# A change to a kernel

A Trainium2 kernel in raw Bass. Each change is traced through the code before it is run; then its result is given, and at the end why.

## The inputs

From the reference program:

~~~python
D_MODEL = 1024
BATCH = 1
SEQ = 512
DEPTH = 1
N_META = 16
BLOCK = 128
META_PAD = BLOCK - N_META
HEAD_DIM = 64
SB_HEADS = (D_MODEL // 2) // HEAD_DIM
RWKV_HEADS = (D_MODEL // 2) // HEAD_DIM
SB_WIDTH = SB_HEADS * HEAD_DIM
RWKV_WIDTH = RWKV_HEADS * HEAD_DIM
MIX_WIDTH = SB_WIDTH + RWKV_WIDTH
D_FF = 2816
W_LORA = 32
A_LORA = 32
G_LORA = 96
N_RWKV_COLS = 3 * RWKV_WIDTH + W_LORA + A_LORA + G_LORA
IN_COLS = 3 * SB_WIDTH + N_RWKV_COLS
RMS_EPS = 1e-6
LNX_EPS = 64e-5
GRID_W = 64
A_HEADS = 4
B_HEADS = 8
NA_ROWS_MAX = 8
NA_COLS = 16
C_HEADS = 8
C_KV_HEADS = 2
WINDOW = 128
T5_BUCKETS = 32
T5_MAX_DIST = 128
N_BRANCH = 3
BRANCH_W = 512
A_COLS = 3 * A_HEADS * 2 * HEAD_DIM
B_COLS = 3 * B_HEADS * HEAD_DIM
C_COLS = (C_HEADS + 2 * C_KV_HEADS) * HEAD_DIM
IN_COLS_2 = A_COLS + B_COLS + C_COLS
EPS = 1e-6
NEG = -1e30
_drawn_inputs = setup_inputs
def setup_inputs(seed=0):
    out = dict(first_inputs(seed))
    for name, value in second_inputs(seed + 1).items():
        if name != "x":
            out[name + "_2"] = value
    return out
def setup_inputs(seed=0):
    import zlib
    import numpy as np
    out = dict(_drawn_inputs(seed))
    spreads = {}
    factors = {'ffn1_norm': 4.651,
     'mix_norm': 2.909,
     'rwkv_w_up': 3.522,
     'rwkv_k_k': 20.167,
     'rwkv_k_a': 2.77,
     'rwkv_lnx_w': 21.291,
     'rwkv_lnx_b': 21.362,
     'ffn2_norm': 6.824,
     'lambda_q2_2': 4.614,
     'lambda_k2_2': 175.288,
     'subln_gain_2': 2.885,
     'sink_logits_2': 66.333,
     'norm_ffn2_2': 3.049}
    for name, (base, spread) in spreads.items():
        noise = np.random.default_rng([zlib.crc32(name.encode()), seed]).standard_normal(out[name].shape)
        drawn = base * np.exp(spread * noise) if base else spread * noise
        out[name] = __import__('jax').numpy.asarray(drawn.astype(out[name].dtype))
    for name, factor in factors.items():
        out[name] = (out[name] * factor).astype(out[name].dtype)
    return out
~~~

## The kernel

This version passes the check below. Parts that the changes do not touch are left out, as marked.

~~~python
import itertools
import math
from contextlib import ExitStack
import numpy as np
import concourse.bass as bass
from concourse import mybir
F32 = mybir.dt.float32
F32R = mybir.dt.float32r
ALU = mybir.AluOpType
ACT = mybir.ActivationFunctionType
AX = mybir.AxisListType
D = 1024
DT = D // 128
NM, SEQ = 16, 512
L = NM + SEQ
HALF = L // 2
DFF = 2816
FT = DFF // 128
HD = 64
EPS = 1e-6
# ... lines 21 to 23 left out
CH = 64
# ... lines 25 to 27 left out
FULL, REAL = "all tokens", "real tokens"
# ... lines 29 to 31 left out
FRONT = CH - NM
LP = FRONT + L
VECS = {}
def _vec_columns():
    at = 0
# ... lines 37 to 41 left out
        VECS[name] = at
        at += n
    return at
NVEC = _vec_columns()
# ... lines 46 to 49 left out
CHUNK = {name: C_CHUNK + 64 * i for i, name in enumerate(
# ... lines 51 to 119 left out
SEMAPHORES = (
    ["load", "cst", "eps", "small", "gate_up", "rows", "stored"]
    + [f"x{k}" for k in range(DT)] + [f"w_in{i}" for i in range(NR)]
    + ["w_hi", "w_lo", "w_used",
# ... lines 124 to 128 left out
       "ends", "chi", "rho", "bonus", "guard", "rec", "kk", "kappa", "kap", "beta",
       "cleared", "scored", "nb", "xc", "fscored", "turned", "bcv", "t1", "tu", "xv", "vh",
       "lt", "half", "pm", "corner", "ks", "rs", "solved", "sa", "updated", "outs", "grown", "state", "yb",
       "y_hi", "y_lo",        "rowc", "lam",
              "hank0", "hank1", "rpb0", "rpb1", "rpb2", "bias",
       "v_moved", "v_turn", "a_min", "a_sink", "a_sq", "f_scl"])
GOES_ON = {"m1": ("lora", 8), "m2": ("knorm", 4), "gated": ("rkb", 4), "a_z": ("sb_z", 24),
           "a_turn": ("sb_turn", 32), "a_val": ("sb_val", 4), "brow": ("xv", 9), "mean": ("sig", 4), "csq": ("asig", 4),
           "sdev": ("ksq", 4), "a_exp": ("sb_keep", 24), "a_sexp": ("tanh", 2), "a_pt": ("sb_pt", 32),
           "vr_root": ("dinv", 4), "g_sig": ("bcv", 18), "m_hi": ("vh", 9),
           "yh": ("kroot", 4), "cen": ("kn", 4), "srec": ("lw", 4), "nt1": ("ran", 4), "nt2": ("am", 4),
           "fin": ("kp", 4), "a_sum": ("sb_scan", 8), "vr_sum": ("sb_diff", 8),
# ... lines 141 to 146 stand in the diff
        self.engine, self.sems, self.passed = engine, sems, {}
    def wait_ge(self, name, value):
        if value > self.passed.get(name, 0):
            self.passed[name] = value
            self.engine.wait_ge(self.sems[name], value + GOES_ON.get(name, ("", 0))[1])
def taken_in_turn(takes, slots):
    at = {}
# ... lines 154 to 160 stand in the diff
ROWS_OF_GRID = "all tokens, halves of whole rows"
DOWN = list(range(0, DFF, SLOT))
def mixer_units():
    units = [("a", h, i) for h in range(4) for i in range(4)]
    for p in range(4):
        units += [("b", p, g) for g in range(4)]
        if p == 0:
            units.append(("root", 0, 0))
        elif p < 3:
# ... lines 170 to 239 left out
def build(nc, dram, out):
    ctx = ExitStack()
    with ctx:
        S = {name: ctx.enter_context(nc.semaphore("s_" + name)) for name in SEMAPHORES}
        S.update({name: S[old] for name, (old, _) in GOES_ON.items()})
        base = -(-nc.sbuf_base // 32) * 32
        total_cols = (nc.sbuf_usable_end - base) // 4
        names = set()
        def place(name, at, *shape, dtype=F32):
            n = -(-int(np.prod(shape)) // 8) * 8
            assert at % 8 == 0 and at + n <= total_cols, (name, at, n, total_cols)
            while name in names:
                name += "_"
            names.add(name)
            t = nc.alloc_sbuf_tensor_at(name, [128, *shape], dtype, offset=base + 4 * at)
            return t[tuple(slice(None) for _ in range(len(shape) + 1))], at + n
        X, at = place("X", 0, DT, L)
        WR, at = place("WR", at, NR, SLOT)
        WH, at = place("WH", at, NSPLIT, SLOT, dtype=F32R)
        WL, at = place("WL", at, NSPLIT, SLOT, dtype=F32R)
        CST, at = place("CST", at, NCONST)
        VEC, at = place("VEC", at, NVEC)
        RT, at = place("RT", at, L)
        TMP, at = place("TMP", at, 4, L)
        SM, at = place("SM", at, 64)
        ENDS, at = place("ENDS", at, 4, 1 + SEQ // CH)
        EPSV = SM[:, 62:64]
        RCOL = SM[:, 56:61]
        AT_N = at
# ... lines 269 to 277 stand in the diff
        QK, at = place("QK", KEEP, 8, L)
        V, at = place("V", at, 5, 512)
        AT_RKV = at
        GAP = AT_RKV - KEEP
        CHANNELS, at = place("CHANNELS", KEEP, GAP + 12 * LP)
        RKV = CHANNELS[:, GAP:].rearrange("p (a n) -> p a n", a=12)
        WA, at = place("WA", at, L)
        XG, AFTER_XG = place("XG", at, L)
        RAW, _ = place("RAW", AFTER_XG, 2, L + 1)
        LORA, _ = place("LORA", AFTER_XG + 4 * L, 2, 512)
        KEEPS, at = place("KEEPS", AT_N, 4, 1344)
        PROD, at = place("PROD", at, 1344)
        RENEW, at = place("RENEW", at, 1344)
        assert at <= FREE
        AFTER, _ = place("AFTER", AFTER_XG, 1792)
        TURNED = [TMP.rearrange("p a n -> p (a n)")[:, 0:1792], AFTER]
        KAPPA, BETA = (CHANNELS[:, 4 * LP * i:4 * LP * (i + 1)].rearrange("p (a n) -> p a n", a=4) for i in range(2))
        LORA_G, at = place("LORA_G", KEEP + 8 * LP, 512)
        ST, at = place("ST", at, 2, 4, HD)
# ... lines 297 to 299 left out
        DEC, at = place("DEC", AT_N, 4, L)
        T, at = place("T", at, 2, 6, L)
# ... lines 302 to 322 left out
        at = chunk_home(0, AT_N, None)
        at = chunk_home(1, at, None)
        at = chunk_home(2, at, 0)
        assert at <= FREE
        at = chunk_home(3, AFTER_BONUS, 768)
        assert at <= (total_cols - L) // 8 * 8
        RS, SA = (flat_tmp[:, 1536 + 256 * i:1792 + 256 * i].rearrange("p (a n) -> p a n", a=4) for i in range(2))
        STT, _ = place("STT", KEEP + 8 * LP + 1024, 4, HD)
        CEN, at = place("CEN", AFTER_BONUS, 2, L)
        SQ2, at = place("SQ2", at, 2, L)
        MEAN, at = place("MEAN", at, 2, L)
        YHI, _ = place("YHI", KEEP, DT, L, dtype=F32R)
        YLO, _ = place("YLO", AT_RKV, DT, L, dtype=F32R)
        QK2, at = place("QK2", FREE, 22, L)
        VA, at = place("VA", at, 5, 512)
        VB, at = place("VB", at, 5, 512)
        VC, AFTER_V = place("VC", at, 5, 128)
        ROWS, at = place("ROWS", AFTER_V, 2, NREL)
        HOT, at = place("HOT", at, NREL)
        TAB, at = place("TAB", at, 12)
        WIN, at = place("WIN", at, NREL)
        YL, at = place("YL", AFTER_V, 12, SEQ, dtype=F32R)
        VT, _ = place("VT", AFTER_V + 8 * SEQ - 64, 4, L)
        OA, _ = place("OA", AFTER_V + 8 * SEQ, 16, 128)
        VMB, at = place("VMB", at, 6, 128)
        STAT, at = place("STAT", at, 6, 5, 2)
        NSINK, at = place("NSINK", at, NH)
        NORMS, at = place("NORMS", at, 4, 16)
        SQUARED, at = place("SQUARED", at, 128)
        assert at <= total_cols
        flat = TMP.rearrange("p a n -> p (a n)")
        VBO = flat[:, 0:1536].rearrange("p (a n) -> p a n", a=3)
        YH, at = place("YH", FREE, 12, SEQ, dtype=F32R)
        MH, at = place("MH", at, DT, SEQ, dtype=F32R)
        ML, at = place("ML", at, DT, SEQ, dtype=F32R)
        assert at <= AFTER_V
        P, at = place("P", AT_N, 6, L)
        PT, at = place("PT", at, 2, 896)
        HANK, at = place("HANK", at, 2, 912)
        BIAS, at = place("BIAS", at, 3, 544)
        assert at <= FREE
        SINK = SM[:, 8:16]
        def cst(name, rows=128, cols=128):
            return CST[0:rows, CONSTS[name]:CONSTS[name] + cols]
        def vec(name, i=0, lo=0, hi=128):
            return VEC[lo:hi, VECS[name] + i:VECS[name] + i + 1]
        def pcols(pair, R, lo=0, hi=128):
# ... lines 370 to 376 left out
        def spans(pair, R):
            if R is FULL:
                return [(PS[:, 2 * pair + a, 0:HALF], a * HALF, (a + 1) * HALF) for a in range(2)]
            if R is ROWS_OF_GRID:
                return [(PS[:, 2 * pair, 0:272], 0, 272), (PS[:, 2 * pair + 1, NM:272], 272, L)]
            return [(PS[:, 2 * pair, 0:SEQ], NM, L)]
        plan = weight_plan(dram)
        U = unit_places(dram)
        scale = HD ** -0.5
        def ffn_takes(f):
            s = FFN[f][5]
            takes = []
            for m in range(FT):
# ... lines 390 to 395 stand in the diff
            first = [(("head", sem, 0), (sem, 1)), (("root", root), ("rt", ROOTS[root]))]
            return first + [(("head", sem, i), (sem, i + 1)) for i in range(1, 8)]
        def qk2_made(i):
# ... lines 399 to 401 left out
        pair_of = taken_in_turn(
            ffn_takes(0) + heads_takes(1, "qk") + value_takes("in_v", 5, "v_out")
            + [(("shift", i), ("sh_raw", i + 1)) for i in range(14)], 4)
        takes = []
        for g in range(2):
            for c in (2 * g, 2 * g + 1):
                takes += [(("lora", c, 0), ("sig", c + 1)), (("lora", c, 1), ("asig", c + 1))]
            takes += [(("ss", c), ("kroot", c + 1)) for c in (2 * g, 2 * g + 1)]
            takes += [(("bs", c), ("bonus", c + 1)) for c in (2 * g, 2 * g + 1)]
        pair_of.update(taken_in_turn(takes, 4))
        takes = []
        for g in range(2):
# ... lines 414 to 420 stand in the diff
        takes += [(("b_t", x), ("v_out2", 13)) for x in range(4)]
        takes += [(("head", "qk2", i), qk2_made(i)) for i in range(21, 26)] + value_takes("c_v", 18, "v_out2")
        takes += [(("lam",), ("lam", 3))]
        pair_of.update(taken_in_turn(takes, 4))
        takes = []
        for i in range(3 * DT):
            takes += [(("g_gate", i), ("g_scaled", i + 1)), (("g_branch", i), ("g_prod", i + 1))]
        takes += [(("w_out_2", m), ("w_added", DT + m + 1)) for m in range(DT)]
        takes += ffn_takes(3) + [(("root", 7), ("rt", ROOTS[7]))]
        pair_of.update(taken_in_turn(takes, 4))
        def ffn_tmp(f):
            return [(("h", f, m), ("h_lo", FT * f + m + 1)) for m in range(FT)]
# ... lines 433 to 439 stand in the diff
                      (("g", m, 2), ("m_lo", m + 1))]
        takes += square_tmp(6) + ffn_tmp(3) + square_tmp(7)
        tmp_of = taken_in_turn(takes, 4)
# ... lines 443 to 459 left out
        def pe_product(e, q, pair_name, parts, halves, R, done, ready=None):
# ... lines 461 to 463 left out
            for name, n in parts:
# ... lines 465 to 478 left out
                last.then_inc(S[done], 1)
        def norm_halves(k):
            return NHI[:, k, :], NLO[:, k, :]
        def tiles_in(R):
            return [(i, a, n) for i, (a, n) in enumerate(TOK) if R is FULL or i > 0]
        def pe_root(e, q, s, R):
            pair, free = pair_of["root", s]
            q.wait_ge("acc", 7 * s + 7)
# ... lines 487 to 490 left out
            last.then_inc(S["rsum"], 1)
        def pe_spread(e, q, s, R):
            pair, _ = pair_of["root", s]
            q.wait_ge("inv", s + 1)
# ... lines 495 to 498 left out
            last.then_inc(S["spread"], 1)
        def act_root(e, q, s, R):
            pair, _ = pair_of["root", s]
            first = tiles_in(R)[0][0]
            q.wait_ge("eps", 2)
            q.wait_ge("rsum", s + 1)
            e.activation(RCOL[:, first:5], PS[:, 2 * pair + 1, HALF + first:HALF + 5], ACT.Sqrt, bias=EPSV[:, 0:1],
                         scale=1.0 / D).then_inc(S["root"], 1)
        def act_spread(e, q, s, R):
            pair, _ = pair_of["root", s]
            q.wait_ge("spread", s + 1)
            e.activation(RT[:, NM:L], PS[:, 2 * pair, 0:SEQ], ACT.Copy).then_inc(S["rt"], 1)
            if R is FULL:
                e.activation(RT[:, 0:NM], PS[:, 2 * pair + 1, 0:NM], ACT.Copy).then_inc(S["rt"], 1)
        def dve_root(e, q, s, R):
            first = tiles_in(R)[0][0]
            q.wait_ge("root", s + 1)
            e.reciprocal(RCOL[:, first:5], RCOL[:, first:5]).then_inc(S["inv"], 1)
        def act_split(e, q, i):
            if i < len(plan):
# ... lines 519 to 521 left out
                e.activation(WH[:, i % NSPLIT, 0:w], WR[:, i % NR, 0:w], ACT.Copy).then_inc(S["w_hi"], 1)
        def dve_split(e, q, i):
            if i < len(plan):
                w = plan[i][1].shape[1]
                q.wait_ge("w_hi", i + 1)
                e.tensor_tensor(WL[:, i % NSPLIT, 0:w], WR[:, i % NR, 0:w],
                                WH[:, i % NSPLIT, 0:w].bitcast(F32), ALU.subtract).then_inc(S["w_lo"], 1)
        def act_square(e, q, s, k, R):
            if k == 0:
                q.wait_ge("rsum", s)
                e.activation(tcols(ACC, R), tcols(X[:, 0, :], R), ACT.Square).then_inc(S["sq"], 1)
            else:
                slot, free = tmp_of["sq", s, k]
                q.wait_ge(*free)
                e.activation(tcols(TMP[:, slot, :], R), tcols(X[:, k, :], R), ACT.Square).then_inc(S["sq"], 1)
        def pool_squares(e, q, s, R):
            for k in range(1, DT):
                slot, _ = tmp_of["sq", s, k]
                q.wait_ge("sq", DT * s + k + 1)
                q.wait_ge("acc", 7 * s + k - 1)
                e.tensor_tensor(tcols(ACC, R), tcols(ACC, R), tcols(TMP[:, slot, :], R),
                                ALU.add).then_inc(S["acc"], 1)
        def act_gained(e, q, gain, k, R):
            hi, x = tcols(NHI[:, k, :], R), tcols(X[:, k, :], R)
            e.activation(hi, x, ACT.Copy, scale=vec(gain, k)).then_inc(S["n_hi"], 1)
        def dve_gained(e, q, ng, gain, k, R):
            hi, lo, x = (tcols(t[:, k, :], R) for t in (NHI, NLO, X))
# ... lines 549 to 563 stand in the diff
                           lambda k: (HH[:, k, :], HL[:, k, :]), R, "w_used",
                           (lambda k: ("h_lo", FT * f + k + 1)) if m == 0 else None)
        def act_ffn(e, q, f, after):
            R, gate, up, down, ng, s = FFN[f]
            for m in range(FT):
# ... lines 569 to 579 stand in the diff
                e.activation(tcols(HH[:, m, :], R), tt, ACT.Copy).then_inc(S["h_hi"], 1)
            for m in range(DT):
                for a in DOWN:
                    act_split(e, q, U[down, m, a] + 2)
                q.wait_ge("added", DT * f + m + 1)
                after(m)
        def dve_ffn(e, q, f, after):
            R, gate, up, down, ng, s = FFN[f]
            for m in range(FT):
                slot, free = tmp_of["h", f, m]
# ... lines 590 to 596 stand in the diff
                q.wait_ge("rt", ROOTS[s])
                q.wait_ge(*free)
                e.tensor_tensor(tt, pcols(pair_of["gate", f, m][0], R), tcols(RT, R),
                                ALU.mult).then_inc(S["scaled"], 1)
                q.wait_ge("silu", done)
                q.wait_ge("w_used", U[up, m] + 1)
                e.tensor_tensor(tt, tt, pcols(pair_of["up", f, m][0], R), ALU.mult).then_inc(S["h1"], 1)
                q.wait_ge("h1", done)
                e.tensor_tensor(tt, tt, tcols(RT, R), ALU.mult).then_inc(S["h2"], 1)
# ... lines 606 to 615 stand in the diff
        def pe_final(e, q, s):
            pe_root(e, q, s, REAL)
            pe_spread(e, q, s, REAL)
        def dve_final(e, q, s, gain):
            dve_root(e, q, s, REAL)
            q.wait_ge("rt", ROOTS[s])
            for k in range(DT):
                e.scalar_tensor_tensor(out=X[:, k, NM:L], in0=X[:, k, NM:L], scalar=vec(gain, k), in1=RT[:, NM:L],
                                       op0=ALU.mult, op1=ALU.mult).then_inc(S["normed"], 1)
        def pe_values(e, q, name, cols):
            per = SLOT // cols
            taken = [pair_of[name, x] for x in range(3)]
# ... lines 628 to 642 left out
        def act_values(e, q, name, cols, dst, s, done):
# ... lines 644 to 647 left out
            q.wait_ge("rt", ROOTS[s])
            for t, (a, n) in enumerate(TOK):
                pair, _ = pair_of[name, t // 2]
                e.activation(dst[0:n, t, :], PS[0:n, 2 * pair + t % 2, 0:cols], ACT.Copy,
                             scale=RCOL[0:n, t:t + 1]).then_inc(S[done], 1)
        def dve_head(e, q, name, sem, i, dst, by, s):
            q.wait_ge("w_used", U[name] + 1)
            q.wait_ge("rt", ROOTS[s])
            e.scalar_tensor_tensor(out=tcols(dst, FULL), in0=pcols(pair_of["head", sem, i][0], FULL), scalar=by,
                                   in1=tcols(RT, FULL), op0=ALU.mult, op1=ALU.mult).then_inc(S[sem], 1)
        def dve_grid_head(e, q, name, i, at, by):
            pair, _ = pair_of["head", "qk2", i]
            q.wait_ge("w_used", U[name] + 1)
            q.wait_ge("rt", ROOTS[5])
# ... lines 662 to 688 left out
        def dve_project_1(e, q):
# ... lines 690 to 699 left out
            for i, name in enumerate(shift_1):
                dve_split(e, q, U[name] + 2)
                if i < 12:
                    rows, mu, dst = 128, vec("mu", i), RKV[:, i, FRONT:LP]
                elif i == 12:
                    rows, mu, dst = 64, vec("mu_wa", 0, 0, 64), WA[0:64, :]
                else:
                    rows, mu, dst = 96, vec("mu_g", 0, 0, 96), XG[0:96, :]
# ... lines 708 to 710 left out
                e.tensor_tensor(v2(RAW[0:rows, r, 1:L + 1]), pcols(pair_of["shift", i][0], FULL, 0, rows),
                                tcols(RT[0:rows, :], FULL), ALU.mult).then_inc(S["sh_raw"], 1)
# ... lines 713 to 715 left out
                e.tensor_tensor(TMP[0:rows, slot, :], RAW[0:rows, r, 0:L], RAW[0:rows, r, 1:L + 1],
                                ALU.subtract).then_inc(S["sh_diff"], 1)
                q.wait_ge("sh_diff", i + 1)
                e.scalar_tensor_tensor(out=dst, in0=TMP[0:rows, slot, :], scalar=mu, in1=RAW[0:rows, r, 1:L + 1],
                                       op0=ALU.mult, op1=ALU.add).then_inc(S["sh_mix"], 1)
# ... lines 721 to 774 left out
        def act_breaking(e, q):
# ... lines 776 to 778 left out
            for kind, p, x, y in sb_order:
                if kind == "z":
                    for half in range(2):
# ... lines 782 to 785 left out
                        e.activation(KEEPS[:, h % 4, a:b], PS[:, n % 4, 0:b - a], ACT.Sigmoid,
                                     scale=-1.0).then_inc(S["sb_keep"], 1)
# ... lines 788 to 848 left out
        def act_prepare(e, q):
            q.wait_ge("sb_copy", 4)
            for y, c in steps_4:
                LW, SIG, KN, INV, SQ, A = PREP[c]
                if y == 0:
                    q.wait_ge("beta", c - 1)
                    q.wait_ge("lora", 2 * c + 1)
                    e.activation(v2(SIG), two(pair_of["lora", c, 0][0]), ACT.Sigmoid,
                                 bias=vec("w0", c)).then_inc(S["sig"], 1)
                    q.wait_ge("lora", 2 * c + 2)
                    e.activation(v2(A), two(pair_of["lora", c, 1][0]), ACT.Sigmoid,
                                 bias=vec("a0", c)).then_inc(S["asig"], 1)
# ... lines 861 to 908 left out
                    e.tensor_tensor(KN, KN, LW, ALU.mult).then_inc(S["kk"], 1)
# ... lines 910 to 928 left out
                    e.tensor_tensor(KAPPA_T[:, c, 1:L], DEC[:, c, 0:L - 1], KN[:, 1:L], ALU.mult).then_inc(S["kappa"], 1)
                    q.wait_ge("kappa", 3 * c + 1)
                    e.tensor_copy(KAPPA_T[:, c, 0:1], KN[:, 0:1]).then_inc(S["kappa"], 1)
                    q.wait_ge("kappa", 3 * c + 2)
                    e.tensor_copy(KAPPA_T[:, c, NM:L:CH], KN[:, NM:L:CH]).then_inc(S["kappa"], 1)
                    q.wait_ge("kappa", 3 * c + 3)
                    e.tensor_tensor(A, A, KN, ALU.mult).then_inc(S["kap"], 1)
                    q.wait_ge("kap", c + 1)
                    e.tensor_tensor(BETA_T[:, c, :], A, INV, ALU.mult).then_inc(S["beta"], 1)
# ... lines 938 to 1080 left out
        def four(bank, w=64):
# ... lines 1082 to 1109 left out
        def dve_rwkv(e, q):
            for c, k in mixed_order:
# ... lines 1112 to 1119 left out
                if k == 1:
# ... lines 1121 to 1127 left out
                    ident = CST[:, CHUNK["ident"]:CHUNK["ident"] + CH].unsqueeze(1).broadcast_to([128, 8, CH])
# ... lines 1129 to 1146 left out
                    e.tensor_tensor(STT, four(chunk_bank["update", c][0]), ST[:, c % 2], ALU.add).then_inc(S["grown"], 1)
# ... lines 1148 to 1183 left out
        def act_head_norm(e, q):
# ... lines 1185 to 1188 left out
            for y, c in steps_6:
                i, yt = c % 2, Y[:, 4 + c, NM:L]
                if y == 1:
                    q.wait_ge("m1", c + 1)
                    q.wait_ge("fin", c - 1)
                    e.activation(MEAN[:, i, NM:L], PS[:, 2 * pair_of["m1", c][0], 0:SEQ], ACT.Copy,
                                 scale=1.0 / HD).then_inc(S["mean"], 1)
# ... lines 1196 to 1198 left out
                if y == 3:
                    q.wait_ge("m2", c + 1)
                    e.activation(MEAN[:, i, NM:L], PS[:, 2 * pair_of["m2", c][0], 0:SEQ], ACT.Sqrt, bias=EPSV[:, 1:2],
                                 scale=1.0 / HD).then_inc(S["sdev"], 1)
# ... lines 1203 to 1284 left out
        def act_project_2(e, q):
            for i, name in enumerate(heads_2):
# ... lines 1287 to 1293 left out
                if i == 20:
                    for t, cols in enumerate(grid_tiles):
                        n = cols.stop - cols.start
                        dst = VB[0:n, t, :] if t < 5 else VBO[:, t - 5, :]
# ... lines 1298 to 1406 left out
        def pe_mixers(e, q):
# ... lines 1408 to 1410 left out
            for u, step in mixer_order(units, "PE"):
                kind, h, i = u
                heads = kind in ("a", "b", "c")
                if step == "turn" and heads:
                    slot, n = p_slot(u), blocks_of(u)
# ... lines 1416 to 1442 left out
                if step == "values" and heads:
                    slot, n, o = place_of[u] % 2, blocks_of(u), out_of(u)
# ... lines 1445 to 1461 left out
                if step == "scores" and heads:
                    banks = score_banks(u)
                    if kind == "a":
                        for half in range(2):
                            cols = slice(half * HALF, (half + 1) * HALF)
                            if ahead(u, 1):
                                done = "a_sum" if half else "a_min"
# ... lines 1469 to 1484 left out
        def act_mixers(e, q):
            for u, step in mixer_order(units, "ACT"):
                kind, h, i = u
                heads = kind in ("a", "b", "c")
                if step == "pt" and heads:
                    slot, n = place_of[u] % 2, blocks_of(u)
# ... lines 1491 to 1529 left out
        def dve_soft(e, q, u):
            kind, h, i = u
            banks, slot = score_banks(u), p_slot(u)
# ... lines 1533 to 1535 left out
            if kind == "a":
                strip, loaded = strip_of(u)
                q.wait_ge(*loaded)
                for half in range(2):
                    cols = slice(half * HALF, (half + 1) * HALF)
                    bias = backwards(strip, 527 + 128 * i - half * HALF, [(1, HALF)])
# ... lines 1542 to 1576 left out
        def dve_mixers(e, q):
# ... lines 1578 to 1580 left out
            for u, step in mixer_order(units, "DVE"):
# ... lines 1582 to 1600 left out
                if step == "join" and kind == "a":
                    slot = p_slot(u)
# ... lines 1603 to 1611 left out
                if step == "join" and kind in ("b", "c"):
# ... lines 1613 to 1618 left out
                    e.reciprocal(stat(u, 4, 0, 2), stat(u, 2, 0, 2)).then_inc(S["a_inv"], 1)
# ... lines 1620 to 1622 left out
                if step == "finlo" and kind == "root":
                    q.wait_ge("vr_root", 1)
                    e.reciprocal(NORMS[:, 3, :], NORMS[:, 2, :]).then_inc(S["vr_inv"], 1)
                if step == "finlo" and kind == "fin":
                    q.wait_ge("yh", count["yh", h])
                    e.scalar_tensor_tensor(out=YL[:, h, :], in0=PS[:, 4, :], scalar=SM[:, 5:6],
                                           in1=YH[:, h, :].bitcast(F32), op0=ALU.mult,
                                           op1=ALU.subtract).then_inc(S["yl"], 1)
                if step == "yl" and kind in ("b", "c") and i == 3:
                    k = (4 if kind == "b" else 8) + h
                    q.wait_ge("yh", count["yh", k])
                    if kind == "b":
                        e.tensor_tensor(YL[:, k, :].rearrange("p (r c) -> p c r", r=8),
                                        PS[:, 6 + h % 2, :].rearrange("p (c r) -> p c r", r=8),
                                        YH[:, k, :].bitcast(F32).rearrange("p (r c) -> p c r", r=8),
                                        ALU.subtract).then_inc(S["yl"], 1)
                    else:
                        e.tensor_tensor(YL[:, k, :], PS[:, 6 + h % 2, :], YH[:, k, :].bitcast(F32),
                                        ALU.subtract).then_inc(S["yl"], 1)
        def sync_strip(e, q, kind, h):
# ... lines 1643 to 1650 left out
            for row, head, first, dims, at, n in pieces:
                src = bass.AP(tensor=bias_rows.tensor, offset=(row * 12 + head) * NREL + first, ap=[[1, 128]] + dims)
                dst = HANK[:, s % 2, at:at + n]
                if len(dims) == 2:
                    dst = dst.rearrange("p (a b) -> p a b", b=dims[1][1])
                e.dma_start(dst, src).then_inc(S["hank%d" % (s % 2)], 16)
        def sync_bias(e, q, b):
            if b >= 3:
                q.wait_ge("a_sum", count["a_sum", (("b", (b - 3) // 4, (b - 3) % 4), 1)])
            slot = BIAS[:, b % 3, 0:1]
# ... lines 1661 to 1684 left out
        def act_gates(e, q):
# ... lines 1686 to 1688 left out
            for m in range(DT):
# ... lines 1690 to 1697 left out
                e.activation(MH[:, m, :], tt, ACT.Copy).then_inc(S["m_hi"], 1)
        def dve_gates(e, q):
            for k in range(DT):
                dve_gained(e, q, 5, "norm_mix_2", k, REAL)
            for m in range(DT):
                for b in range(3):
# ... lines 1704 to 1716 left out
                    if b > 0:
                        q.wait_ge("g_prod", t + 1)
                        q.wait_ge("g_sum", 2 * m + b - 1)
                        e.tensor_tensor(tt, tt, TMP[:, tmp_of["g", m, b - 1][0], 0:SEQ], ALU.add).then_inc(S["g_sum"], 1)
                q.wait_ge("m_hi", m + 1)
                e.tensor_tensor(ML[:, m, :], tt, MH[:, m, :].bitcast(F32), ALU.subtract).then_inc(S["m_lo"], 1)
# ... lines 1723 to 1727 left out
        def sync_program(e):
            q = Waits(e, S)
            for k in range(DT):
                e.dma_start(X[:, k, NM:L], dram["x_real"][:, k, :]).then_inc(S["x%d" % k], 16)
                if k < 2:
                    sync_weights(e, q, k, k + 1)
            e.dma_start(CST[:, :], dram["consts"]).then_inc(S["cst"], 16)
# ... lines 1735 to 1738 left out
            for k in range(DT):
                q.wait_ge("normed", DT + k + 1)
                e.dma_start(out[:, k, :], X[:, k, NM:L]).then_inc(S["stored"], 16)
            q.wait_ge("stored", 16 * DT)
            q.wait_ge("rows", 16)
        def pool_program(e):
            q = Waits(e, S)
            q.wait_ge("load", 32)
            pool_squares(e, q, 0, FULL)
            q.wait_ge("cst", 16)
            pool_squares(e, q, 1, FULL)
            pool_breaking(e, q)
            pool_prepare(e, q)
            pool_rwkv(e, q)
            pool_squares(e, q, 2, REAL)
# ... lines 1754 to 1761 stand in the diff
            pool_squares(e, q, 7, REAL)
        def scalar_program(e):
            q = Waits(e, S)
            e.dma_start(VEC[:, :], dram["vecs"]).then_inc(S["load"], 16)
            e.dma_start(X[:, :, 0:NM], dram["meta_1"]).then_inc(S["load"], 16)
            q.wait_ge("load", 32)
            for k in range(DT):
# ... lines 1769 to 1771 left out
                act_gained(e, q, "ffn1_norm", k, FULL)
                act_square(e, q, 0, k, FULL)
            q.wait_ge("cst", 16)
            def to_mix(m):
                act_gained(e, q, "mix_norm", m, FULL)
                act_square(e, q, 1, m, FULL)
            def to_mix_2(m):
                act_gained(e, q, "norm_mix_2", m, FULL)
                act_square(e, q, 5, m, FULL)
            act_ffn(e, q, 0, to_mix)
            act_project_1(e, q)
            act_breaking(e, q)
            act_prepare(e, q)
# ... lines 1785 to 1798 stand in the diff
            act_gates(e, q)
            act_out(e, q, "w_out_2", "norm_ffn2_2", 6, DT)
            act_ffn(e, q, 3, lambda m: act_square(e, q, 7, m, REAL))
            act_root(e, q, 7, REAL)
            act_spread(e, q, 7, REAL)
        def tensor_program(e):
            q = Waits(e, S)
            q.wait_ge("load", 32)
            q.wait_ge("cst", 16)
            pe_ffn(e, q, 0)
            pe_project_1(e, q)
            pe_breaking(e, q)
            pe_prepare(e, q)
            pe_rwkv(e, q)
# ... lines 1813 to 1819 stand in the diff
            pe_gates(e, q)
            pe_out(e, q, "w_out_2", lambda k: (MH[:, k, :], ML[:, k, :]), lambda k: ("m_lo", k + 1))
            pe_ffn(e, q, 3)
            pe_final(e, q, 7)
        def vector_program(e):
            q = Waits(e, S)
            q.wait_ge("load", 32)
            e.memset(EPSV[:, 0:1], EPS).then_inc(S["eps"], 1)
            e.memset(EPSV[:, 1:2], LNX_EPS).then_inc(S["eps"], 1)
            for k in range(DT):
# ... lines 1830 to 1832 left out
                dve_gained(e, q, 0, "ffn1_norm", k, FULL)
            q.wait_ge("cst", 16)
            dve_ffn(e, q, 0, lambda m: dve_gained(e, q, 1, "mix_norm", m, FULL))
            dve_project_1(e, q)
            dve_breaking(e, q)
            dve_prepare(e, q)
# ... lines 1839 to 1849 stand in the diff
            dve_gates(e, q)
            dve_out(e, q, "w_out_2", "norm_ffn2_2", 6, DT)
            dve_ffn(e, q, 3, lambda m: None)
            dve_final(e, q, 7, "final_norm_2")
# ... lines 1854 to 1908 left out
    for n, at in (("a", 0), ("b", 1536)):
# ... lines 1910 to 1924 left out
        at = 8 * (first - SEEN[g])
# ... lines 1926 to 1939 left out
~~~

## The check

Each version is built for the chip and then run in the instruction-level simulator with its race detector on. The run must end, and the outputs must be finite and agree with the reference within bounds. A version can fail by a data race, a semaphore race, a deadlock, NaN or inf, wrong values, a read of memory that it has not written, or a refusal by the build. The simulator fills memory that was never written with NaN and refuses most reads of bytes that still belong to an earlier tile.

## Change 1, to the kernel above

~~~diff
--- before.py
+++ after.py
@@ -141,6 +141,8 @@
            "a_y": ("rk", 4), "a_den": ("chi", 4), "a_inv": ("rho", 4), "a_scl": ("bonus", 4),
            "a_nl": ("guard", 4), "vr_inv": ("rec", 4), "yl": ("ends", 8),
            "g_scaled": ("nb", 9), "g_prod": ("xc", 9), "g_sum": ("t1", 9), "m_lo": ("rs", 9),
+           "meta_gain": ("kk", 4), "meta_hi": ("dec", 4), "meta_sq": ("kap", 4), "meta_lo": ("beta", 4),
+           "meta_acc": ("kappa", 12), "two_w": ("fscored", 9), "folded": ("turned", 18), "both_gains": ("cleared", 4),
            "qk2": ("qk", 8), "v_out2": ("v_out", 5)}
 class Waits:
     def __init__(self, engine, sems):
@@ -154,7 +156,7 @@
     for i, (name, _) in enumerate(takes):
         at[name] = (i % slots, takes[i - slots][1] if i >= slots else ("load", 0))
     return at
-ROOTS = [2, 4, 5, 6, 8, 10, 11, 12]
+ROOTS = [2, 4, 5, 8, 7, 10, 11, 12]
 FFN = [(FULL, "ffn1_gate", "ffn1_up", "ffn1_down", 0, 0), (REAL, "ffn2_gate", "ffn2_up", "ffn2_down", 2, 2),
        (FULL, "ffn1_gate_2", "ffn1_up_2", "ffn1_down_2", 3, 4),
        (REAL, "ffn2_gate_2", "ffn2_up_2", "ffn2_down_2", 6, 6)]
@@ -269,9 +271,13 @@
         NHI, at = place("NHI", at, DT, L, dtype=F32R)
         NLO, at = place("NLO", at, DT, L, dtype=F32R)
         FREE = at
+        ACC_2, _ = place("ACC_2", total_cols // 8 * 8 - 2 * L, L)
         ACC, _ = place("ACC", (total_cols - L) // 8 * 8, L)
         HH, at = place("HH", FREE, FT, L, dtype=F32R)
         HL, at = place("HL", at, FT, L, dtype=F32R)
+        META, at = place("META", at, 2, DT, NM)
+        FOLD, at = place("FOLD", at, 24)
+        assert at <= total_cols // 8 * 8 - 2 * L
         PS = ctx.enter_context(nc.psum_tensor("PS", [128, 8, 512], F32))
         bias_rows = nc.dram_tensor("bias_rows", [2, 12, NREL], F32).ap()
         Y, KEEP = place("Y", FREE, DT, L)
@@ -390,6 +396,8 @@
                 takes.append((("gate", f, m), ("scaled", FT * f + m + 1)))
                 if m == 0:
                     takes.append((("root", s), ("rt", ROOTS[s])))
+                if f == 2 and m == 1:
+                    takes.append((("root", 3), ("rt", ROOTS[3])))
                 takes.append((("up", f, m), ("h1", FT * f + m + 1)))
             return takes + [(("down", f, m), ("added", DT * f + m + 1)) for m in range(DT)]
         def heads_takes(root, sem):
@@ -414,7 +422,7 @@
             for name, sem in (("m1", "mean"), ("m2", "sdev"), ("ggate", "fin")):
                 takes += [((name, c), (sem, c + 1)) for c in (2 * g, 2 * g + 1)]
         takes += [(("w_out", m), ("w_added", m + 1)) for m in range(DT)]
-        takes += ffn_takes(1) + [(("root", 3), ("rt", ROOTS[3]))] + ffn_takes(2)
+        takes += ffn_takes(1) + ffn_takes(2)
         takes += heads_takes(5, "qk2") + value_takes("a_v", 5, "v_out2")
         takes += [(("brow", x), ("rowc", 3)) for x in range(2)]
         takes += [(("head", "qk2", i), qk2_made(i)) for i in range(8, 21)]
@@ -433,7 +441,9 @@
         def square_tmp(s):
             return [(("sq", s, k), ("acc", 7 * s + k)) for k in range(1, DT)]
         takes = square_tmp(0) + ffn_tmp(0) + square_tmp(1) + [(("shift", i), ("sh_mix", i + 1)) for i in range(14)]
-        takes += square_tmp(2) + ffn_tmp(1) + square_tmp(3) + square_tmp(4) + ffn_tmp(2) + square_tmp(5)
+        takes += square_tmp(2) + ffn_tmp(1)
+        takes += [(("sq", s, k), ("acc", 21 + 2 * k - 4 + s)) for k in range(1, DT) for s in (3, 4)]
+        takes += ffn_tmp(2) + square_tmp(5)
         takes += [(("kept", x), ("a_val", 48)) for x in range(4)]
         for m in range(DT):
             takes += [(("g", m, 0), ("g_sum", 2 * m + 1)), (("g", m, 1), ("g_sum", 2 * m + 2)),
@@ -549,15 +559,111 @@
             q.wait_ge("n_hi", DT * ng + k + 1)
             e.scalar_tensor_tensor(out=lo, in0=x, scalar=vec(gain, k), in1=hi.bitcast(F32), op0=ALU.mult,
                                    op1=ALU.subtract).then_inc(S["n_lo"], 1)
+        GAINS, W_EPS, RCOL_1 = FOLD[:, 0:8], FOLD[:, 8:13], FOLD[:, 16:20]
+        TWO_PAIR = pair_of["root", 4][0]
+        NEW_SUMS = PS[:, 2 * TWO_PAIR + 1, HALF:HALF + 5]
+        OLD_SUMS = PS[:, 2 * TWO_PAIR + 1, HALF + 8:HALF + 12]
+        def act_to_meta(e, q, m):
+            e.activation(NHI[:, m, NM:L], X[:, m, NM:L], ACT.Copy, scale=GAINS[:, m:m + 1]).then_inc(S["n_hi"], 1)
+            for s, dst, gain in ((3, ACC, 1.0), (4, ACC_2, vec("final_norm", m))):
+                if m > 0:
+                    slot, free = tmp_of["sq", s, m]
+                    q.wait_ge(*free)
+                    dst = TMP[:, slot, :]
+                e.activation(dst[:, NM:L], X[:, m, NM:L], ACT.Square, scale=gain).then_inc(S["sq"], 1)
+            if m == 0:
+                q.wait_ge("meta_gain", 1)
+                e.activation(NHI[:, :, 0:NM], META[:, 0], ACT.Copy).then_inc(S["meta_hi"], 1)
+                e.activation(META[:, 1], X[:, :, 0:NM], ACT.Square).then_inc(S["meta_sq"], 1)
+        def dve_to_meta(e, q, m):
+            if m == 0:
+                q.wait_ge("small", 48)
+                gains = VEC[:, VECS["norm_ffn1_2"]:VECS["norm_ffn1_2"] + DT].unsqueeze(2).broadcast_to([128, DT, NM])
+                e.tensor_tensor(META[:, 0], X[:, :, 0:NM], gains, ALU.mult).then_inc(S["meta_gain"], 1)
+            q.wait_ge("n_hi", DT * 3 + m + 1)
+            e.scalar_tensor_tensor(out=NLO[:, m, NM:L], in0=X[:, m, NM:L], scalar=GAINS[:, m:m + 1],
+                                   in1=NHI[:, m, NM:L].bitcast(F32), op0=ALU.mult, op1=ALU.subtract).then_inc(S["n_lo"], 1)
+            if m == 1:
+                q.wait_ge("meta_hi", 1)
+                e.tensor_tensor(NLO[:, :, 0:NM], META[:, 0], NHI[:, :, 0:NM].bitcast(F32),
+                                ALU.subtract).then_inc(S["meta_lo"], 1)
+                q.wait_ge("meta_sq", 1)
+                e.tensor_reduce(ACC_2[:, 0:NM], META[:, 1].rearrange("p k n -> p n k"), axis=AX.X,
+                                op=ALU.add).then_inc(S["meta_acc"], 1)
+        def pool_to_meta(e, q):
+            for k in range(1, DT):
+                for s, dst in ((3, ACC), (4, ACC_2)):
+                    done = 21 + 2 * k - 4 + s
+                    slot, _ = tmp_of["sq", s, k]
+                    q.wait_ge("sq", 24 + 2 * k + s - 2)
+                    q.wait_ge("acc", done - 2 if k > 1 else 0)
+                    e.tensor_tensor(dst[:, NM:L], dst[:, NM:L], TMP[:, slot, NM:L], ALU.add).then_inc(S["acc"], 1)
+        def pe_two_roots(e, q):
+            _, free = pair_of["root", 4]
+            q.wait_ge("acc", 35)
+            q.wait_ge("meta_acc", 1)
+            q.wait_ge(*free)
+            for i, a, n in tiles_in(FULL):
+                last = e.matmul(NEW_SUMS[:, i:i + 1], ACC_2[:, a:a + 128], cst("ones", 128, 1), start=True, stop=True)
+            last.then_inc(S["rsum"], 1)
+            for i, a, n in tiles_in(REAL):
+                last = e.matmul(OLD_SUMS[:, i - 1:i], ACC[:, a:a + 128], cst("ones", 128, 1), start=True, stop=True)
+            last.then_inc(S["rsum"], 1)
+        def dve_two_roots(e, q):
+            q.wait_ge("rsum", 5)
+            e.tensor_copy(W_EPS[:, 0:1], EPSV[:, 0:1]).then_inc(S["two_w"], 1)
+            e.tensor_scalar(W_EPS[:, 1:5], OLD_SUMS, EPS / D, EPS * EPS, ALU.mult, ALU.add).then_inc(S["two_w"], 1)
+            q.wait_ge("two_w", 2)
+            e.scalar_tensor_tensor(out=RCOL, in0=NEW_SUMS, scalar=1.0 / D, in1=W_EPS, op0=ALU.mult,
+                                   op1=ALU.add).then_inc(S["folded"], 1)
+            q.wait_ge("root", 4)
+            e.reciprocal(RCOL, RCOL).then_inc(S["inv"], 1)
+            q.wait_ge("root", 5)
+            e.reciprocal(RCOL_1, RCOL_1).then_inc(S["inv"], 1)
+        def act_two_roots(e, q):
+            q.wait_ge("folded", 1)
+            e.activation(RCOL, RCOL, ACT.Sqrt).then_inc(S["root"], 1)
+            e.activation(RCOL_1, OLD_SUMS, ACT.Sqrt, bias=EPSV[:, 0:1], scale=1.0 / D).then_inc(S["root"], 1)
+        def pe_folded_spread(e, q):
+            q.wait_ge("inv", 4)
+            q.wait_ge("root", 5)
+            for i, a, n in tiles_in(FULL):
+                o = PS[:, 2 * TWO_PAIR, a - NM:a - NM + n] if i else PS[:, 2 * TWO_PAIR + 1, 0:NM]
+                last = e.matmul(o, RCOL[:, i:i + 1].broadcast_to([128, 128]), cst("ident", 128, n),
+                                start=True, stop=True)
+            last.then_inc(S["spread"], 1)
+        def act_folded_spread(e, q):
+            q.wait_ge("spread", 4)
+            e.activation(RT[:, NM:L], PS[:, 2 * TWO_PAIR, 0:SEQ], ACT.Copy).then_inc(S["rt"], 1)
+            e.activation(RT[:, 0:NM], PS[:, 2 * TWO_PAIR + 1, 0:NM], ACT.Copy).then_inc(S["rt"], 1)
+        def pe_old_spread(e, q):
+            pair, free = pair_of["root", 3]
+            q.wait_ge("inv", 5)
+            q.wait_ge(*free)
+            for i, a, n in tiles_in(REAL):
+                last = e.matmul(PS[:, 2 * pair, a - NM:a - NM + n], RCOL_1[:, i - 1:i].broadcast_to([128, 128]),
+                                cst("ident", 128, n), start=True, stop=True)
+            last.then_inc(S["spread"], 1)
+        def act_old_spread(e, q):
+            q.wait_ge("spread", 5)
+            e.activation(ACC_2[:, NM:L], PS[:, 2 * pair_of["root", 3][0], 0:SEQ], ACT.Copy).then_inc(S["rt"], 1)
         def pe_ffn(e, q, f):
             R, gate, up, down, ng, s = FFN[f]
             for m in range(FT):
+                if m == 0 and f == 2:
+                    q.wait_ge("meta_lo", 1)
                 pe_product(e, q, ("gate", f, m), [((gate, m), DT)], norm_halves, R, "w_used",
                            (lambda k: ("n_lo", DT * ng + k + 1)) if m == 0 else None)
-                if m == 0:
+                if m == 0 and f == 2:
+                    pe_two_roots(e, q)
+                elif m == 0:
                     pe_root(e, q, s, R)
+                if m == 1 and f == 2:
+                    pe_old_spread(e, q)
                 pe_product(e, q, ("up", f, m), [((up, m), DT)], norm_halves, R, "w_used")
-                if m == 0:
+                if m == 0 and f == 2:
+                    pe_folded_spread(e, q)
+                elif m == 0:
                     pe_spread(e, q, s, R)
             for m in range(DT):
                 pe_product(e, q, ("down", f, m), [((down, m, a), (min(a + SLOT, DFF) - a) // 128) for a in DOWN],
@@ -569,11 +675,17 @@
                 slot, _ = tmp_of["h", f, m]
                 tt = tcols(TMP[:, slot, :], R)
                 act_split(e, q, U[gate, m] + 2)
-                if m == 0:
+                if m == 0 and f == 2:
+                    act_two_roots(e, q)
+                elif m == 0:
                     act_root(e, q, s, R)
                 act_split(e, q, U[up, m] + 2)
-                if m == 0:
+                if m == 0 and f == 2:
+                    act_folded_spread(e, q)
+                elif m == 0:
                     act_spread(e, q, s, R)
+                if m == 1 and f == 2:
+                    act_old_spread(e, q)
                 q.wait_ge("scaled", FT * f + m + 1)
                 e.activation(tt, tt, ACT.Silu).then_inc(S["silu"], 1)
                 q.wait_ge("h2", FT * f + m + 1)
@@ -590,7 +702,9 @@
                 tt = tcols(TMP[:, slot, :], R)
                 done = FT * f + m + 1
                 dve_split(e, q, U[gate, m] + 2)
-                if m == 0:
+                if m == 0 and f == 2:
+                    dve_two_roots(e, q)
+                elif m == 0:
                     dve_root(e, q, s, R)
                 dve_split(e, q, U[up, m] + 2)
                 q.wait_ge("w_used", U[gate, m] + 1)
@@ -606,10 +720,16 @@
                 q.wait_ge("h_hi", done)
                 e.tensor_tensor(tcols(HL[:, m, :], R), tt, tcols(HH[:, m, :], R).bitcast(F32),
                                 ALU.subtract).then_inc(S["h_lo"], 1)
+                if f == 2 and 2 <= m < 2 + DT:
+                    q.wait_ge("rt", ROOTS[3])
+                    e.scalar_tensor_tensor(out=X[:, m - 2, NM:L], in0=X[:, m - 2, NM:L], scalar=vec("final_norm", m - 2),
+                                           in1=ACC_2[:, NM:L], op0=ALU.mult, op1=ALU.mult).then_inc(S["normed"], 1)
             for m in range(DT):
                 for a in DOWN:
                     dve_split(e, q, U[down, m, a] + 2)
                 q.wait_ge("w_used", U[down, m, DOWN[-1]] + 1)
+                if f >= 2:
+                    q.wait_ge("normed", DT)
                 e.scalar_tensor_tensor(out=tcols(X[:, m, :], R), in0=pcols(pair_of["down", f, m][0], R), scalar=0.5,
                                        in1=tcols(X[:, m, :], R), op0=ALU.mult, op1=ALU.add).then_inc(S["added"], 1)
                 after(m)
@@ -1754,8 +1874,7 @@
             q.wait_ge("sq", 3 * DT)
             q.wait_ge("n_lo", 3 * DT)
             e.dma_start(X[:, :, 0:NM], dram["meta_2"]).then_inc(S["small"], 16)
-            pool_squares(e, q, 3, REAL)
-            pool_squares(e, q, 4, FULL)
+            pool_to_meta(e, q)
             pool_squares(e, q, 5, FULL)
             pool_project_2(e, q)
             pool_squares(e, q, 6, REAL)
@@ -1785,14 +1904,7 @@
             act_rwkv(e, q)
             act_head_norm(e, q)
             act_out(e, q, "w_out", "ffn2_norm", 2, 0)
-            act_ffn(e, q, 1, lambda m: act_square(e, q, 3, m, REAL))
-            act_root(e, q, 3, REAL)
-            act_spread(e, q, 3, REAL)
-            q.wait_ge("small", 48)
-            for k in range(DT):
-                q.wait_ge("normed", k + 1)
-                act_gained(e, q, "norm_ffn1_2", k, FULL)
-                act_square(e, q, 4, k, FULL)
+            act_ffn(e, q, 1, lambda m: act_to_meta(e, q, m))
             act_ffn(e, q, 2, to_mix_2)
             act_project_2(e, q)
             act_mixers(e, q)
@@ -1813,7 +1925,6 @@
             pe_head_norm(e, q)
             pe_out(e, q, "w_out", lambda k: (YHI[:, k, :], YLO[:, k, :]), lambda k: ("y_lo", k + 1))
             pe_ffn(e, q, 1)
-            pe_final(e, q, 3)
             pe_ffn(e, q, 2)
             pe_project_2(e, q)
             pe_mixers(e, q)
@@ -1839,11 +1950,10 @@
             dve_rwkv(e, q)
             dve_head_norm(e, q)
             dve_out(e, q, "w_out", "ffn2_norm", 2, 0)
-            dve_ffn(e, q, 1, lambda m: None)
-            dve_final(e, q, 3, "final_norm")
-            q.wait_ge("small", 48)
-            for k in range(DT):
-                dve_gained(e, q, 3, "norm_ffn1_2", k, FULL)
+            e.tensor_tensor(GAINS, VEC[:, VECS["final_norm"]:VECS["final_norm"] + DT],
+                            VEC[:, VECS["norm_ffn1_2"]:VECS["norm_ffn1_2"] + DT], ALU.mult).then_inc(S["both_gains"], 1)
+            q.wait_ge("both_gains", 1)
+            dve_ffn(e, q, 1, lambda m: dve_to_meta(e, q, m))
             dve_ffn(e, q, 2, lambda m: dve_gained(e, q, 4, "norm_mix_2", m, FULL))
             dve_project_2(e, q)
             dve_mixers(e, q)
~~~

### Trace

1. Hunks in order.
- `GOES_ON` gains eight names that continue used semaphores (`kk`, `dec`, `kap`, `beta`, `kappa`, `fscored`, `turned`, `cleared`).
- `ROOTS[3], ROOTS[4]` become 8 and 7.
- `ACC_2`, `META`, `FOLD` are placed above `HL`.
- `ffn_takes` adds root 3 at f=2, m=1. The separate root 3 goes from the pair list.
- TMP takes of squares 3 and 4 interleave.
- New two-root functions; `pe_ffn`, `act_ffn`, `dve_ffn` branch on f==2; the final-norm write of X moves into `dve_ffn`.
- Pool, ACT, PE and DVE programs lose the stage between FFN 1 and FFN 2.

2. Space. `HL` ends at FREE + 2·22·528 = FREE+23232; `META` takes 256 and `FOLD` 24, ending at FREE+23512. With `ACC_2` and `ACC` (1056) the need is FREE+24568 columns. The passing placement already ends, via QK2 (11616), VA, VB, VC (to 17376), YL (23520), VMB (24288), STAT (24352), NSINK, NORMS, SQUARED, near FREE+24552 or more, depending on `NH`. So the new need exceeds a proven one by at most 16 columns. `total_cols` and FREE rest on left-out constants; a failure needs an exact fit.

3. Is the algebra right? The old chain gives y = x·g·r1 and then 1/sqrt(mean(y²)+eps). The combined factor is 1/sqrt(S2/D + eps·(S1/D+eps)). `tensor_scalar(W_EPS[:, 1:5], OLD_SUMS, EPS / D, EPS * EPS, ...)` gives eps·S1/D+eps². S2 comes from Square with `scale=vec("final_norm", m)`. For meta tokens `W_EPS[:, 0:1]` is EPS and their squares use unscaled X. `GAINS` is the product of both gains; `META[:, 0]` uses only `norm_ffn1_2`. Both sides agree.

4. `sq` and `acc` counts. Before: sq=24, acc=21. ACT adds s=3 then s=4 for each m, so sq for (k,3) is 24+2k+1 and for (k,4) 24+2k+2; pool waits `24 + 2 * k + s - 2`, the same. acc: k=1 gives 22, 23; k=4 gives 28, 29; k=7 gives 34, 35. Each waits two back, its own accumulator's previous add. The end is sq=40, acc=35, as `pool_squares(5)` expects. TMP: (3,3) takes the slot of (3,1), free at acc 22, which matches `21 + 2 * k - 4 + s`.

5. ACC reuse. ACT writes ACC at m=0 without an rsum wait. `act_root(2)` earlier in ACT waited rsum 3, so PE's read is over. `ACC_2` lies above the old chunk space, whose users precede `w_out`. At s=5, `q.wait_ge("rsum", s)` waits 5, reached after `OLD_SUMS` read ACC.

6. Meta handshake. DVE at m=0 waits small 48, increments meta_gain, then waits n_hi 25. ACT after `added` 9 issues n_hi and two squares, then waits meta_gain. DVE's increment precedes its wait on ACT, so no cycle. ACT's Square of `X[:, :, 0:NM]` follows meta_gain, hence also the DMA. DVE at m=1 waits meta_hi and meta_sq, both issued at ACT's m=0. Pool's DMA waits only sq 24 and n_lo 24, reached earlier.

7. Overwriting `NHI`/`NLO` during the down products: `added` for m=0 follows a down product, and the Trainium skill states that matmuls complete in program order, so every gate and up read is finished. PE's f=2 gate waits `meta_lo` 1 and per k `n_lo` 24+k+1; n_hi is implied through DVE.

8. GAINS. DVE writes it after `dve_out` and waits both_gains. ACT reads it after `added`, which DVE issues later. FOLD's bytes lay in the rwkv region, whose results all feed w_out.

9. PSUM turns. Let gate0 be take b: root4 b+1, up0 b+2, gate1 b+3, root3 b+4 (gate0's pair, free at scaled 45), up1 b+5 (root4's pair, rt 7), gate2 b+6, up2 b+7, gate3 b+8 (rt 8). PE issues gate0, two roots, up0, folded spread, gate1, old spread, up1: the same order.

10. Counters. rsum goes 3→4→5; only 5 is waited. root 4 is RCOL and root 5 RCOL_1. inv 4, 5 and spread 4, 5 follow. rt: the folded spread raises 5 to 7 and the old one to 8, matching ROOTS. Root 5 then expects rsum 6, root 6, inv 6, spread 6, rt 10: all continue.

11. Bank conflict in TWO_PAIR? Both sums share bank 2·pair+1. DVE reads after rsum 5. ACT reads `OLD_SUMS` after `folded` 1, so DVE's two PSUM reads have completed. DVE's later reciprocals touch SBUF only. `pe_folded_spread` writes that bank at 0:16 after `inv` 4 and `root` 5, which covers DVE and ACT. The Trainium skill makes any two engines in one bank and quadrant a collision; here all three are chained. Each sum is a single start/stop matmul, so clearing bits loses nothing.

12. Unwritten reads? `ACC_2[:, 0:128]` covers 0:16 from the tensor_reduce and 16:128 from ACT and pool; `meta_acc` 1 and acc 35 cover both. Rows 16..127 of RCOL column 0 are finite and meet zeros of ident.

13. Deadlock at the old spread? PE waits scaled 45, which DVE gives after rt 7; ACT gives rt 7 after spread 4, issued by PE before gate1. `inv` 5 needs root 5, issued by ACT before its next split. ACT at m=1 waits spread 5 before silu; up1 needs only rt 7, so even a split tied to up1's completion resolves. DVE waits rt 8 at m=2, after silu of m=1.

14. X rewrite. DVE at m=2..9 overwrites `X[:, m-2]`; all ACT reads fed acc and n_hi, already behind rsum 5 and n_lo. ACT's overwrite of `ACC_2` follows PE's read through folded. The `added` update waits normed 8. The final stores wait normed 9..16, and `dve_final(7)` adds 9..16. The removed `normed` waits in ACT go with `act_gained`.

15. Alias bases. Printed code shows kk 4, kap 4, beta 4, kappa 3·4=12. The increments of `dec`, `fscored`, `turned`, `cleared` are left out. None of the eight is reused by another entry. A base set too high would hang and one set too low could race, but nothing printed contradicts them.

16. Legality. Each DVE instruction has at most one PSUM input and SBUF inputs starting at partition 0; pool touches only SBUF; the broadcast gain follows the pattern of `unsqueeze(1).broadcast_to`.

17. Weighing: no fault was found. The riskiest new access is the folded spread into the bank still holding the sums, closed by `q.wait_ge("root", 5)` with `q.wait_ge("inv", 4)`. Remaining doubt is the unseen alias bases and the close space total. The forecast is a pass.

Verdict before the run: it passes the check (chance of passing: 84 in 100).

### Result

The version passed the check. It also gave the right result on a Trainium2 chip.

## Why change 1 passed

A near version failed with a data race:

~~~text
PsumBankConflict: PSUM bank conflict (core 0): PE WRITE(PS) and the earlier Activation READ(PS) both use PSUM bank 5, partitions 0-31, and nothing orders them: the earlier instruction is Activation instruction #543 and engine PE is only synchronized with Activation instructions through #542.
Prior Instruction I-2638 : ACT Activation out=[dt.float32@FOLD_66_set+16:[[24, 128], [1, 4]]] in=[dt.float32@PS_set+2832:[[4096, 128], [1, 4]], dt.float32@SM_57_set+62:[[64, 128], [1, 1]], 0.0009765625, 0] func=ActivationFunctionType.Sqrt  update:S[s_root]++1
[cut]
~~~

From that version to this one:

~~~diff
--- before.py
+++ after.py
@@ -627,4 +627,5 @@
         def pe_folded_spread(e, q):
             q.wait_ge("inv", 4)
+            q.wait_ge("root", 5)
             for i, a, n in tiles_in(FULL):
                 o = PS[:, 2 * TWO_PAIR, a - NM:a - NM + n] if i else PS[:, 2 * TWO_PAIR + 1, 0:NM]
~~~

The sums and the meta part of the folded spread share one PSUM bank. `NEW_SUMS` and `OLD_SUMS` sit in `PS[:, 2 * TWO_PAIR + 1, ...]`, and `pe_folded_spread` writes `PS[:, 2 * TWO_PAIR + 1, 0:NM]` while `i` is 0. The columns are disjoint. The rule, from the PSUM page, is that two engines in one bank and quadrant at once collide, disjoint columns included.

`act_two_roots` issues two square roots. The first gives `root` 4 and touches only `RCOL` in SBUF. The second reads `OLD_SUMS` from PSUM and gives `root` 5. `inv` 4 comes from the reciprocal after `root` 4, so it orders PE behind the first root only. The added `q.wait_ge("root", 5)` orders PE behind the second.

The near version's message names this pair. The earlier ACT read at `PS_set+2832` is 5·512 + 272, which is bank 5 at `HALF + 8`, written to `FOLD_66_set+16`, that is `RCOL_1`. PE "is only synchronized with Activation instructions through #542", the instruction before #543, which fits the first root.

DVE's two PSUM reads are closed separately: `folded` 1 precedes `root` 4, hence also `inv` 4. In the parent kernel `pe_spread` needed no such wait, because `act_root` had one square root per norm and `inv` followed it.

The trace in hindsight. The forecast was right. Step 11 decided it: it asked about the shared bank and closed it with `inv` 4 and `root` 5; the near version has the `inv` 4 wait and lacks the `root` 5 wait. Recounting the `sq`, `acc`, `rt` and pair numbers of steps 4, 9 and 10 gives the same values. Step 15 rested on left-out increments of `dec`, `fscored`, `turned` and `cleared`, step 8 on left-out uses of the rwkv region, and step 2 on an unprinted `NH` and total; the pass settles the space total and shows that the bases neither hang nor race in the simulator.

To carry over. When a change puts a second result in a PSUM bank that another engine still reads, check that the wait before the next PE write to that bank covers the last read of each engine, not just the one on the path of the data being written.
